# A change to a kernel

A Trainium2 kernel in raw Bass. Each change is traced through the code before it is run; then its result is given, and at the end why.

## The inputs

From the reference program:

~~~python
D_MODEL = 1024
BATCH = 1
SEQ = 256
DEPTH = 2
N_A_LAYERS = DEPTH // 2
N_B_LAYERS = DEPTH - N_A_LAYERS
QB = 128
DA_HEAD_DIM = 64
DA_HEADS = D_MODEL // (2 * DA_HEAD_DIM)
DA_QK = DA_HEADS * 2 * DA_HEAD_DIM
DA_V = DA_HEADS * 2 * DA_HEAD_DIM
DA_IN = 2 * DA_QK + DA_V + DA_V
LAMBDA_INIT = tuple(0.8 - 0.6 * math.exp(-0.3 * l) for l in range(N_A_LAYERS))
SB_HEAD_DIM = 64
SB_HEADS = D_MODEL // SB_HEAD_DIM
SB_W = SB_HEADS * SB_HEAD_DIM
SB_IN = SB_W + SB_W
ROPE_THETA = 500000.0
ROT_DIM = DA_HEAD_DIM // 4
RMS_EPS = 1e-6
N_AB_LAYERS = (DEPTH + 1) // 2
N_C_LAYERS = DEPTH // 2
M_HEADS = 4
M_QK_DIM = 64
M_V_DIM = 128
M_CHUNK = 64
GATE_SOFTCAP = 15.0
G_HEADS = 4
G_K_DIM = 128
G_V_DIM = 128
G_CHUNK = 64
SHORT_CONV = 4
C_HEADS = 8
C_K_DIM = D_MODEL // C_HEADS
C_V_DIM = D_MODEL // C_HEADS
C_CHUNK = 32
D_FF = 2816
FFN_CONV = 3
EPS = 1e-6
M_QK = M_HEADS * M_QK_DIM
M_V = M_HEADS * M_V_DIM
G_QK = G_HEADS * G_K_DIM
G_V = G_HEADS * G_V_DIM
def setup_inputs(seed=0):
    out = dict(first_inputs(seed))
    for name, value in second_inputs(seed + 1).items():
        if name != "x":
            out[name + "_2"] = value
    return out
def setup_inputs(seed=0):
    import zlib
    import numpy as np
    out = dict(_drawn_inputs(seed))
    spreads = {}
    factors = {'a_q_norm': 3.567,
     'a_k_norm': 3.083,
     'a_lk2': 8.0,
     'a_subln': 2.781,
     'kv_norm': 4.094,
     'b_norm': 3.904,
     'norm_gains_2': 3.275,
     'ab_m_norm_2': 8.0,
     'ab_g_a_log_2': 8.0,
     'ab_g_dt_bias_2': 3.098,
     'ab_g_norm_2': 8.0,
     'c_lb_logits_2': 8.0,
     'c_norm_2': 8.0,
     'ffn_conv_b_2': 8.0}
    for name, (base, spread) in spreads.items():
        noise = np.random.default_rng([zlib.crc32(name.encode()), seed]).standard_normal(out[name].shape)
        drawn = base * np.exp(spread * noise) if base else spread * noise
        out[name] = __import__('jax').numpy.asarray(drawn.astype(out[name].dtype))
    for name, factor in factors.items():
        out[name] = (out[name] * factor).astype(out[name].dtype)
    return out
~~~

## The kernel

This version passes the check below. Parts that the changes do not touch are left out, as marked.

~~~python
import itertools
import math
import numpy as np
import concourse.bass as bass
from concourse import mybir
F32 = mybir.dt.float32
F32R = mybir.dt.float32r
I32 = mybir.dt.int32
ALU = mybir.AluOpType
ACT = mybir.ActivationFunctionType
AX = mybir.AxisListType
P = 128
D = 1024
S = 256
ST = S // P
KT = D // P
NC = 512
EPS = 1e-6
# ... lines 19 to 22 left out
FT = D_FF // P
# ... lines 24 to 35 left out
def _rows():
# ... lines 37 to 44 left out
    for l in range(2):
        for i, name in enumerate(("tap0", "tap1", "tap2", "bias")):
# ... lines 47 to 49 left out
def _const():
    at = 0
    for name, n in [("causal_neg", P), ("cos", ST * ROT // 2), ("sin", ST * ROT // 2), ("upper", P),
                    ("after", P), ("sb_neg", P), ("neg_ones", P), ("ones", P), ("sb_bias", P), ("stack", 16),
# ... lines 54 to 60 left out
def constant_table():
# ... lines 62 to 70 left out
    put("ones", 1.0)
# ... lines 72 to 139 left out
def weight_pieces(a):
    pieces = []
    def quarter(w, col, i):
        pieces.append(w[i * PK * P:(i + 1) * PK * P, col:col + NC].reshape(PK, P, NC).transpose(1, 0, 2))
    def chunks(w, first, n):
        for c in range(n):
            for i in range(4):
                quarter(w, first + c * NC, i)
    def out(w, order=A_OUT):
        for c, i in order:
            quarter(w, c * NC, i)
# ... lines 151 to 188 left out
        self.queue, self.done, self.value = queue, nc.alloc_semaphore(f"{name}_done"), {}
# ... lines 190 to 192 left out
    def mark(self, *step):
        self.count += 1
        if step:
            self.value[step] = self.count
        return 1
    def also(self, *step):
        self.value[step] = self.count
    def wait_ge(self, other, *step):
        value = other.value.get(step, 1)
        if self.met.get(other.done.name, 0) < value:
            self.met[other.done.name] = value
            self.q.wait_ge(other.done, value)
def build(nc, a, out):
# ... lines 206 to 218 left out
    big = sb("big", 4 * ST * D)
# ... lines 220 to 238 left out
    psum = nc.alloc_psum_tensor("psum", [P, 8, NC], F32)
    def c_(name, lo=0, hi=None):
        at, n = CONST[name]
        return const[:, at + lo:at + (n if hi is None else hi)]
# ... lines 243 to 245 left out
    def view(buf, at, *dims):
        n = 1
        for d in dims:
            n *= d
        v = buf[:, at:at + n]
        if len(dims) == 1:
            return v
        names = "abcd"[:len(dims)]
        return v.rearrange(f"p ({' '.join(names)}) -> p {' '.join(names)}",
                           **{m: d for m, d in zip(names[1:], dims[1:])})
# ... lines 256 to 277 left out
    def act_hi():
# ... lines 279 to 285 left out
        act.q.activation(w_hi[i % SPLIT][:, :], raw[i % RAW][:, :], ACT.Copy).then_inc(act.done, act.mark("hi", i))
    def dve_lo():
        i = dve.turn
        dve.turn += 1
        if i >= n_pieces:
            return
        dve.wait_ge(act, "hi", i)
        dve.q.tensor_tensor(w_lo[i % SPLIT][:, :], raw[i % RAW][:, :], w_hi[i % SPLIT][:, :].bitcast(F32),
                            ALU.subtract).then_inc(dve.done, dve.mark("lo", i))
# ... lines 295 to 299 left out
    def mm(o, lhs, rhs, start=True, stop=True, loose=False):
        kw = {"skip_group_check": True} if loose else {}
        return pe.q.matmul(o, lhs, rhs, start=start, stop=stop, **kw)
# ... lines 303 to 307 left out
    def tr(o, src, n=P):
        return pe.q.transpose(o, src, ident[0:n, 0:n])
# ... lines 310 to 354 left out
    def token_products(n, i, t, src_t, bank):
        hi, lo = (view(w[n % SPLIT], 0, PK, NC) for w in (w_hi, w_lo))
        for kk in range(PK):
            k = i * PK + kk
            last = mm3(psum[:, bank, :], [v[:, k, t * P:(t + 1) * P] for v in src_t], (hi[:, kk, :], lo[:, kk, :]),
# ... lines 360 to 371 left out
    def act_token_half(name, c, dst, pair, norm=None):
        act.wait_ge(pe, "half0", name, c)
        scale = 1.0
        if norm:
            act.wait_ge(act, "rstd", norm, 0)
            scale = norm_rstd[norm][0]
        act.q.activation(dst[:, 0], psum[:, 2 * pair, :], ACT.Copy, scale=scale).then_inc(
# ... lines 379 to 387 left out
    def act_feature_half(name, c, dst, pair, scale=1.0):
        act.wait_ge(pe, "half0", name, c)
        act.q.activation(dst[:, 0:2, :], psum[:, 2 * pair, :].rearrange("p (f t) -> p f t", f=2), ACT.Copy,
                         scale=scale).then_inc(act.done, act.mark("ev", name, c))
    def dve_feature_half(name, c, dst, pair, scale=1.0):
        dve.wait_ge(pe, "half1", name, c)
        dve.q.tensor_scalar(dst[:, 2:4, :], psum[:, 2 * pair + 1, :].rearrange("p (f t) -> p f t", f=2), scale, None,
# ... lines 395 to 397 left out
    eps1, eps4, eps64 = tiny(1), tiny(1), tiny(1)
    def act_rstd(sums, n, dst, *step, eps=eps1):
        act.wait_ge(pool, "eps")
        act.q.activation(dst, sums, ACT.Ln, scale=1.0 / n, bias=eps).then_inc(act.done, act.mark("ln", *step))
        act.wait_ge(act, "ln", *step)
        act.q.activation(dst, dst, ACT.Exp, scale=-0.5).then_inc(act.done, act.mark("rstd", *step))
# ... lines 404 to 424 left out
    def pe_rms_row(name, bank, *free):
# ... lines 426 to 428 left out
        for t in range(ST):
            last = mm(psum[:, bank, t * P:(t + 1) * P], c_("ones"), rms_diag[:, t, :])
        last.then_inc(pe.done, pe.mark("rms_row", name))
    def dve_rms_row(name, bank):
        dve.wait_ge(pe, "rms_row", name)
        dve.q.tensor_copy(rms_row, psum[:, bank, 0:S]).then_inc(dve.done, dve.mark("rms_row", name))
    def dve_feature_rms(name, c, dst, pair, scale, norm):
        dve.wait_ge(dve, "rms_row", norm)
        for b in range(2):
            dve.wait_ge(pe, f"half{b}", name, c)
            dve.q.scalar_tensor_tensor(dst[:, 2 * b:2 * b + 2, :],
                                       psum[:, 2 * pair + b, :].rearrange("p (f t) -> p f t", f=2), scale,
                                       rms_row.unsqueeze(1).broadcast_to([P, 2, S]), ALU.mult, ALU.mult).then_inc(
                dve.done, dve.mark(EV[b], name, c))
    def pe_feature(name, src, kk, ready, bank=None):
        b = 4 + kk if bank is None else bank
        for step in ready:
            pe.wait_ge(*step)
        for j in range(2):
            for t in range(ST):
                last = tr(psum[:, b, (j * ST + t) * P:(j * ST + t + 1) * P],
# ... lines 450 to 453 left out
    def act_first_features(name, dst, gain):
        act.wait_ge(pe, "turned", name, 0)
        for k in range(2):
            act.q.activation(dst[0][:, k, :], x_turned(k), ACT.Copy, scale=gain(k)).then_inc(
# ... lines 458 to 464 left out
    def act_feature(name, kk, dsts, turned=None, bank=None):
        b = 4 + kk if bank is None else bank
        act.wait_ge(pe, "turned", turned or name, kk)
        for (hi, lo), gain in dsts:
            for j in range(2):
                last = act.q.activation(hi[:, 2 * kk + j, :], psum[:, b, j * S:(j + 1) * S], ACT.Copy,
                                        scale=gain(2 * kk + j) if gain else 1.0)
        last.then_inc(act.done, act.mark("hi", name, kk))
    def dve_feature(name, kk, dsts, bank=None):
        b = 4 + kk if bank is None else bank
# ... lines 475 to 566 left out
    def act_first_hi(half):
        act.q.wait_ge(arrived[0] if half else in_half, 16)
        cs = slice(half * NC, (half + 1) * NC)
        act.q.activation(w_hi[0][:, cs], raw[0][:, cs], ACT.Copy).then_inc(act.done, act.mark("first_hi", half))
# ... lines 571 to 612 left out
    def pool_start():
        pool.q.memset(warm, 1.0).then_inc(pool.done, pool.mark("warm"))
        pool.q.memset(eps1, EPS)
        pool.q.memset(eps4, 4 * EPS)
        pool.q.memset(eps64, DA_DIM * EPS).then_inc(pool.done, pool.mark("eps"))
# ... lines 618 to 652 left out
    proj = view(big, 0, ST, 4 * D)
# ... lines 654 to 689 left out
    def act_a_gates(c):
        for b in range(2):
            act.wait_ge(pe, f"half{b}", "A", c)
            act.q.activation(a_chunk(c)[:, b], psum[:, b, :], ACT.Silu, scale=norm_rstd["na"][b]).then_inc(
# ... lines 694 to 711 left out
    def pe_a_turn(c):
# ... lines 713 to 719 left out
        for t in range(ST):
            for j in range(4):
                last = tr(psum[:, b + t, j * P:(j + 1) * P], a_chunk(c)[:, t, j * P:(j + 1) * P])
# ... lines 723 to 735 left out
    def act_a_turned(c):
        act.wait_ge(pe, "A.turned", c)
        act.q.activation(a_feat(c)[:, :, 0:P], b4(A_TURN_BANK[c]), ACT.Copy, scale=qk_col[:, c % 2:c % 2 + 1]).then_inc(
# ... lines 739 to 782 left out
    def pe_a_mixed(h):
# ... lines 784 to 791 left out
        for j in range(3):
            last = tr(bt[:, j * P:(j + 1) * P], mixed[h % 2][:, j * P:(j + 1) * P])
# ... lines 794 to 807 left out
    def act_a_mixed(h):
# ... lines 809 to 811 left out
        act.q.activation(mixed_t[h % 2], bt[:, 0:3 * P], ACT.Copy).then_inc(act.done, act.mark("A.mixT", h))
    def act_a_probs(h):
# ... lines 814 to 817 left out
        for t in range(ST):
            for c in range(2):
                g = 2 * (h % 4) + c
                last = act.q.activation(probs[z][:, c, tile_cols[t]], sc[:, c, tile_cols[t]], ACT.Exp,
                                        bias=peak[z][:, t, c:c + 1], scale=qk_rstd[:, 2 * (h // 4), t, g:g + 1],
# ... lines 823 to 932 left out
    def act_a():
# ... lines 934 to 940 left out
        act.q.activation(ident_r[:, :], ident, ACT.Copy)
        act.q.activation(causal_r[:, :], c_("causal_neg"), ACT.Copy).then_inc(act.done, act.mark("A.causal"))
# ... lines 943 to 1016 left out
    def dve_a_parameters():
# ... lines 1018 to 1021 left out
        for i, (name, half) in enumerate((("cos", 0), ("sin", 1), ("sin", 0), ("cos", 1))):
            last = dve.q.tensor_tensor(
                turns[:, :, i], c_(name).rearrange("p (t d) -> p t d", t=ST).unsqueeze(1).broadcast_to([P, 2, ST, 8]),
# ... lines 1025 to 1117 left out
    bv_tok, b_gate = view(big, 0, ST, D), view(big, ST * D, KT, S)
    bo_t, by_t = view(big, 2 * ST * D, KT, S), normed[:, :, :].rearrange("p t (j s) -> p (t j) s", s=S)
# ... lines 1120 to 1137 left out
    def pe_b_quarter(n):
        if n < 16:
# ... lines 1140 to 1142 left out
            pe.also("B.quarter", n)
# ... lines 1144 to 1180 left out
    def pe_b_value(hp):
        i, bank = hp % 2, 2 + hp % 2
# ... lines 1183 to 1188 left out
        for c, r, vh in heads:
            mm(psum[r, bank, 0:S], bv_tok[:, 0, vh], stick[i][:, c, 0:S], True, False, True)
        for c, r, vh in heads:
            last = mm(psum[r, bank, P:S], bv_tok[:, 1, vh], stick[i][:, c, S:384], False, True, True)
# ... lines 1193 to 1196 left out
    def act_yb(kk):
        act.wait_ge(dve, "B.gated", YB_PART[kk])
        act.wait_ge(pe, "B.quarter", 12 + kk)
        act.q.activation(u2_t[0][:, yb_tiles(kk), :], by_t[:, yb_tiles(kk), :], ACT.Copy).then_inc(
# ... lines 1201 to 1206 left out
    def act_b_soft(hp):
# ... lines 1208 to 1213 left out
        act.q.activation(work[i], work[i], ACT.Exp, scale=-1.0).then_inc(act.done, act.mark("B.exp", hp))
        act.wait_ge(act, "B.exp", hp)
        act.q.activation(work[i], work[i], ACT.Ln, bias=1.0).then_inc(act.done, act.mark("B.ln", hp))
    def act_b_neg():
        act.q.wait_ge(in_const, 16)
        act.q.activation(sb_neg_r[:, :], c_("sb_neg"), ACT.Copy)
        act.q.activation(neg_ones_r[:, :], c_("neg_ones"), ACT.Copy)
        act.q.activation(sb_bias_r[:, :], c_("sb_bias"), ACT.Copy).then_inc(act.done, act.mark("B.neg"))
# ... lines 1222 to 1387 left out
                    dve_feature("nb2", 2, NB2)
                    dve_feature("nb2", 3, NB2)
                    dve_rms_row("nb", 2)
            dve_feature_rms("B", c, b_features(c), c % 2, b_scale(c), "nb")
            if c == 0:
                dve_lower_bounds()
        for n in b_quarters(0):
            dve_b_quarter(n)
        dve_b_plus(0)
        dve_b_soft(0)
        for n in b_quarters(1):
            dve_b_quarter(n)
        for step in range(2, HP + 1):
            if step >= 3:
                dve_b_out(step - 3)
            dve_b_plus(step - 1)
            dve_b_soft(step - 1)
            dve_b_quarter(6 + step)
            if step == 7:
                dve_b_gated(0)
        dve_b_out(6)
        dve_b_quarter(15)
        dve_yb(0)
        dve_yb(1)
        dve_feature_rms("B", 7, b_gates(7), 0, 1.0, "nb")
        dve_b_out(7)
        dve_b_gated(1)
        dve_b_gated(2)
        dve_lo()
        dve_lo()
        dve_yb(2)
        dve_yb(3)
        dve_lo()
        dve_gate_w()
        for _ in range(3):
            dve_lo()
        dve_add("Bo", 0)
        dve_lo()
        dve_feature("n00", 0, N00)
        dve_feature("n00", 1, N00)
        dve_lo()
        dve_add("Bo", 1)
    cv = feat
    v1 = view(big, 0, ST, M_HEADS, P + 1)
    o_gate = view(big, 1032, ST, NC)
    g_gate = view(big, 2056, ST, NC)
# ... lines 1434 to 1439 stand in the diff
    sq_qk = [normed[:, i, :].rearrange("p (f s) -> p f s", s=S) for i in range(2)]
    taps_out = sq_qk
    ym = normed
    gu, gu_f = view(scr, 0, 4, ST, P), view(scr, 0, 2, NC)
    kd, state = view(scr, 0, 4, P), view(scr, 512, 4, P)
    dg = view(scr, 1024, 8, P)
    attn = view(scr, 2048, 8, P)
    at_ = view(scr, 3072, 8, P)
    at_near, at_far = view(scr, 4096, 8, HB), view(scr, 4608, 8, HB)
    cm = [view(scr, 5120 + i * 512, 8, HB) for i in range(2)]
    v_new, rhs = view(scr, 4096, ST, 4, P), view(scr, 5120, ST, 4, P)
    xb = view(scr, 6144, 2, 2, 4, HB)
    o_raw = view(scr, 6144, ST, 4, P)
    xt = view(scr, 7168, 8, P)
    yy = view(scr, 8192, 8, HB)
    g_sq = view(scr, 8192, ST, 4, P)
    gq, gk, gv = cv[:, 4:8, :], cv[:, 8:12, :], cv[:, 12:16, :]
    g_tok, th = tiny(ST, 16), tiny(ST, 8)
    f_soft, a_pos, a_s, a_s2, a_log1, beta, gate, u_tok, a_tok, enm = [tiny(ST, 4) for _ in range(10)]
    ln_rk, rk, b_rk, eps_q = [tiny(ST, 4) for _ in range(4)]
    ea, eg, b_eg = tiny(4), tiny(4), tiny(4)
    den, nd = tiny(ST, 4), tiny(ST, 4)
    half_rstd = tiny(ST)
    id4 = ident.unsqueeze(1).broadcast_to([P, 4, P])
    LAST = len(LEVELS) - 1
    K_, Q_, V_, M_ = range(4)
    AB_PAIR = (0, 1, 0, 1, 0, 1, 1)
    def quad(buf, q):
        return buf[:, 4 * q:4 * q + 4, :]
    def b4(b):
        return psum[:, b, :].rearrange("p (j n) -> p j n", n=P)
    def level_mask(i):
        return c_("levels", i * HB, (i + 1) * HB)
    def row_bcast(rows_of, h, dst):
        rows = slice(64 * (h // 2), 64 * (h // 2) + 2)
        return mm(dst, c_("select", h * P, (h + 1) * P)[rows, :], rows_of[rows, :])
    HEAD_ROWS = 66
    def head_rows_out(bank, t, tokens):
        for at in (0, 64):
            last = mm(psum[at:at + 2, bank, t * P:(t + 1) * P], tokens[:, t, at // 32:at // 32 + 2], ident)
        return last
    def tok_heads(v):
        return v.rearrange("p (t h) -> p t h", t=ST)
    def over_heads(v):
        return v.unsqueeze(2).broadcast_to([P, 4, P])
    def ab_evicted(c):
# ... lines 1486 to 1491 left out
    def act_gate_w():
        act.q.wait_ge(in_gate_w, 16)
        act.wait_ge(dve, "B.gated", 2)
        act.q.activation(gate_both[:, :, 0, :], gate_w[:, :, :], ACT.Copy).then_inc(act.done, act.mark("AB.gate_w"))
# ... lines 1496 to 1511 left out
    def pe_gate_tokens():
        pe.wait_ge(dve, "AB.g_row")
        for t in range(ST):
            last = mm(psum[:, 5, t * 16:(t + 1) * 16], g_row[0:32, t * P:(t + 1) * P], c_("stack")[0:32, :])
# ... lines 1516 to 1524 left out
    def act_gates():
        act.wait_ge(dve, "AB.g_tok")
        act.q.preload_act_table_set("silu_and_others")
        act.q.activation(th, g_tok[:, :, 0:8], ACT.Tanh, scale=1.0 / 15.0).then_inc(act.done, act.mark("AB.tanh"))
        act.q.preload_act_table_set("natural_log_exp_and_others")
        act.wait_ge(act, "AB.tanh")
        act.q.activation(f_soft, th[:, :, 4:8], ACT.Exp, scale=-15.0).then_inc(act.done, act.mark("AB.f_exp"))
        act.q.activation(a_pos, g_tok[:, :, 8:12], ACT.Abs).then_inc(act.done, act.mark("AB.a_abs"))
        act.q.activation(beta, g_tok[:, :, 12:16], ACT.Exp, scale=-1.0).then_inc(act.done, act.mark("AB.b_exp"))
        act.wait_ge(act, "AB.a_abs")
        act.q.activation(a_pos, a_pos, ACT.Exp, scale=-1.0).then_inc(act.done, act.mark("AB.a_exp"))
# ... lines 1536 to 1538 left out
        act.q.activation(f_soft, f_soft, ACT.Ln, bias=1.0).then_inc(act.done, act.mark("AB.f_ln"))
# ... lines 1540 to 1570 left out
    def pe_u():
        pe.wait_ge(act, "AB.f_ln")
        pe.wait_ge(dve, "AB.g_row")
        mm(psum[:, 4, 0:4], c_("upper"), f_soft[:, 0, :])
        mm(psum[:, 4, 4:8], c_("ones"), f_soft[:, 0, :], True, False)
        mm(psum[:, 4, 4:8], c_("upper"), f_soft[:, 1, :], False, True).then_inc(pe.done, pe.mark("AB.u"))
    def dve_u():
        dve.wait_ge(pe, "AB.u")
        dve.q.tensor_copy(u_tok, tok_heads(psum[:, 4, 0:8])).then_inc(dve.done, dve.mark("AB.u"))
# ... lines 1580 to 1588 left out
    def dve_c_row():
        dve.wait_ge(pe, "AB.a_rows")
        dve.q.tensor_tensor_scan(c_row[0:HEAD_ROWS, :], c_("ones")[0:HEAD_ROWS, 0:1].broadcast_to([HEAD_ROWS, S]),
                                 psum[0:HEAD_ROWS, 5, 0:S], 0.0,
                                 ALU.mult, ALU.max).then_inc(dve.done, dve.mark("AB.c_row"))
    def pe_c_tokens():
        pe.wait_ge(dve, "AB.c_row")
        for t in range(ST):
            last = tr(psum[:, 4, t * P:t * P + HEAD_ROWS], c_row[0:HEAD_ROWS, t * P:(t + 1) * P], HEAD_ROWS)
# ... lines 1598 to 1606 left out
    CONV = {K_: (8, "conv_g", 12, 4), Q_: (4, "conv_g", 12, 0), V_: (12, "conv_g", 12, 8), M_: (0, "conv_m", 4, 0)}
# ... lines 1608 to 1612 left out
    def act_tap3(c):
        tiles, taps, stride, base = CONV[c]
        act.wait_ge(dve, "ev", "AB", c)
        for f in range(4):
            act.q.activation(cv[:, tiles + f, :], raw_cv[c % 2][:, f, :], ACT.Copy,
                             scale=col(taps, 3 * stride + base + f)).then_inc(act.done, act.mark("tap3", c, f))
    def dve_taps_of(c, fs):
        tiles, taps, stride, base = CONV[c]
        for tap in (2, 1, 0):
            back = 3 - tap
            for f in fs:
                if tap == 2:
                    dve.wait_ge(act, "tap3", c, f)
                else:
                    dve.wait_ge(dve, "tap", c, tap + 1, f)
                dst = cv[:, tiles + f, :]
                dve.q.scalar_tensor_tensor(dst[:, back:], raw_cv[c % 2][:, f, 0:S - back],
                                           col(taps, tap * stride + base + f), dst[:, back:], ALU.mult,
                                           ALU.add).then_inc(dve.done, dve.mark("tap", c, tap, f))
        dve.also("conv", c)
    def act_v_product(n):
        tiles, taps, stride, base = CONV[V_]
        if n < 2:
            act.wait_ge(pe, "AB.ss", n)
            act.wait_ge(act, "AB.sq", n)
        else:
            act.wait_ge(pool, "AB.add", 0)
        for f in range(4):
            last = act.q.activation(taps_out[n % 2][:, f, :], raw_cv[0][:, f, :], ACT.Copy,
                                    scale=col(taps, (2 - n) * stride + base + f))
        last.then_inc(act.done, act.mark("AB.product", n))
    def pool_v_add(n):
        pool.wait_ge(act, "AB.product", n)
        pool.wait_ge(act, "tap3", V_, 3)
        if n:
            pool.wait_ge(pool, "AB.add", n - 1)
        dst = gv[:, :, n + 1:]
        pool.q.tensor_tensor(dst, dst, taps_out[n % 2][:, :, 0:S - n - 1], ALU.add).then_inc(
            pool.done, pool.mark("AB.add", n))
        if n == 2:
            pool.also("conv", V_)
    def act_conv_silu(c):
        tiles = CONV[c][0]
        act.wait_ge(pool if c == V_ else dve, "conv", c)
        act.q.activation(cv[:, tiles:tiles + 4, :], cv[:, tiles:tiles + 4, :], ACT.Silu).then_inc(
            act.done, act.mark("cv", c))
    def act_sq(c):
        act.wait_ge(act, "cv", c)
        act.wait_ge(act, "square", "n00", c)
        act.q.activation(sq_qk[c], cv[:, CONV[c][0]:CONV[c][0] + 4, :], ACT.Square).then_inc(
            act.done, act.mark("AB.sq", c))
# ... lines 1664 to 1673 stand in the diff
        for i in range(2):
            last = mm(psum[:, 6 + i, :], c_("after"), gu_f[:, i, :])
        last.then_inc(pe.done, pe.mark("AB.gsum"))
    def pe_eg():
        pe.wait_ge(dve, "AB.gate")
        mm(psum[:, 5, 0:4], c_("upper"), gate[:, 1, :]).then_inc(pe.done, pe.mark("AB.eg"))
# ... lines 1680 to 1691 stand in the diff
        act.wait_ge(pe, "AB.gsum")
        act.wait_ge(act, "AB.ln_rk")
        for h in range(4):
            for t in range(ST):
                last = act.q.activation(dg[:, 2 * h + t, :], psum[:, 6 + h // 2, (h % 2) * S + t * P:][:, 0:P], ACT.Exp,
                                        bias=ln_rk[:, t, h:h + 1])
            if h % 2:
                last.then_inc(act.done, act.mark("AB.dg", h // 2))
    def dve_b_rk():
        dve.wait_ge(act, "AB.rk")
        dve.wait_ge(dve, "AB.beta")
        dve.q.tensor_tensor(b_rk, beta, rk, ALU.mult).then_inc(dve.done, dve.mark("AB.b_rk"))
        dve.wait_ge(act, "AB.eg")
        dve.wait_ge(dve, "AB.b_rk")
        dve.q.tensor_tensor(b_eg, b_rk[:, 1, :], eg, ALU.mult).then_inc(dve.done, dve.mark("AB.b_eg"))
    def pe_b_rows():
        pe.wait_ge(dve, "AB.b_rk")
        pe.wait_ge(dve, "AB.enm")
        for t in range(ST):
            last = head_rows_out(4, t, b_rk)
        last.then_inc(pe.done, pe.mark("AB.b_rows"))
    def dve_b_rows():
        dve.wait_ge(pe, "AB.b_rows")
        dve.q.tensor_copy(b_row[0:HEAD_ROWS, :], psum[0:HEAD_ROWS, 4, 0:S]).then_inc(dve.done, dve.mark("AB.b_row"))
    def pe_b_bcast():
        pe.wait_ge(dve, "AB.b_row")
        pe.wait_ge(act, "AB.dg", 0)
        pe.wait_ge(act, "AB.dg", 1)
        for h in (0, 2, 1, 3):
            last = row_bcast(b_row, h, psum[:, 6 + h // 2, (h % 2) * S:(h % 2 + 1) * S])
        last.then_inc(pe.done, pe.mark("AB.b_bcast"))
    def pe_kk():
        pe.wait_ge(act, "cv", K_)
        pe.wait_ge(act, "AB.rk")
        pe.wait_ge(act, "AB.eg")
        pe.wait_ge(dve, "AB.b_row")
        for j in range(8):
            last = mm(psum[:, 4 + j // 4, (j % 4) * P:(j % 4 + 1) * P], gk[:, j // 2, blk(j)], gk[:, j // 2, blk(j)])
            if j % 4 == 3:
                last.then_inc(pe.done, pe.mark("AB.kk", j // 4))
    def dve_at():
        for q in range(2):
            dve.wait_ge(act, "AB.dg", q)
            dve.wait_ge(pe, "AB.b_bcast")
            dve.q.tensor_tensor(quad(at_, q), quad(dg, q), b4(6 + q), ALU.mult).then_inc(
                dve.done, dve.mark("AB.at0", q))
            dve.wait_ge(pe, "AB.kk", q)
            dve.wait_ge(dve, "AB.at0", q)
            for dst, g, cols in ((at_near, 0, 0), (at_near, 1, 1), (at_far, 0, 1)):
                r, cols = halves[g], halves[cols]
                last = dve.q.tensor_tensor(quad(dst, q)[halves[side(q, g)]], quad(at_, q)[r, :, cols],
                                           b4(4 + q)[r, :, cols], ALU.mult)
            last.then_inc(dve.done, dve.mark("AB.at", q))
    def pe_kq():
        pe.wait_ge(act, "cv", Q_)
        for q in range(2):
            pe.wait_ge(dve, "AB.at0", q)
            for j in range(4 * q, 4 * q + 4):
                last = mm(psum[:, 6 + q, (j % 4) * P:(j % 4 + 1) * P], gk[:, j // 2, blk(j)], gq[:, j // 2, blk(j)])
            last.then_inc(pe.done, pe.mark("AB.kq", q))
    def pe_k_t():
        pe.wait_ge(dve, "AB.at", 1)
        for h in range(4):
            last = tr(psum[:, 5, h * P:(h + 1) * P], gk[:, h, 0:P])
        last.then_inc(pe.done, pe.mark("AB.k_t"))
    def dve_attn():
        for q in range(2):
            dve.wait_ge(pe, "AB.kq", q)
            dve.q.tensor_tensor(quad(attn, q), quad(dg, q), b4(6 + q), ALU.mult).then_inc(
                dve.done, dve.mark("AB.attn", q))
    def dve_kd():
        dve.wait_ge(pe, "AB.k_t")
        for h in range(4):
            last = dve.q.tensor_scalar(kd[:, h, :], psum[:, 5, h * P:(h + 1) * P], dg[:, 2 * h, P - 1:P], None, ALU.mult)
# ... lines 1766 to 1773 stand in the diff
    def x_(q, j):
        return xb[:, q, 0, j, :]
    def xt_(q, j):
        return xb[:, q, 1, j, :]
    def h4(b, half=0):
        return psum[:, b, 4 * HB * half:4 * HB * (half + 1)].rearrange("p (j n) -> p j n", n=HB)
# ... lines 1780 to 1786 stand in the diff
            last.then_inc(pe.done, pe.mark("AB.cm_t", q))
    def dve_level0():
        id64 = c_("ident64").unsqueeze(1).broadcast_to([P, 4, HB])
        for q in range(2):
            dve.wait_ge(pe, "AB.cm_t", q)
            dve.q.scalar_tensor_tensor(xb[:, q, 0], h4(4 + q), -1.0, id64, ALU.mult, ALU.add)
            dve.wait_ge(pool, "AB.cm", 0)
            if q == 0:
                last = dve.q.scalar_tensor_tensor(xb[:, q, 1], quad(cm[0], q), -1.0, id64, ALU.mult, ALU.add)
            else:
                for g in range(2):
                    r = halves[side(q, g)]
                    last = dve.q.scalar_tensor_tensor(xb[halves[g], q, 1], quad(cm[0], q)[r], -1.0, id64[r], ALU.mult,
                                                      ALU.add)
            last.then_inc(dve.done, dve.mark("AB.xx", 0, q))
    def pe_cx(i):
        if i < LAST:
            pe.wait_ge(pool, "AB.cm", i)
        for q in range(2):
            pe.wait_ge(dve, "AB.xx", i - 1, q)
        for j in range(4):
            for g in range(2) if i < LAST else (1,):
                for q in range(2):
                    if i < LAST:
                        r = halves[side(q, g)]
                        last = mm(h4(4 + q)[halves[g], j, :], cm[i % 2][r, 4 * q + j, :], x_(q, j)[r])
                    else:
                        r = halves[side(q, 0)]
                        last = mm(h4(4 + q)[HB:P, j, :], at_far[r, 4 * q + j, :], x_(q, j)[r])
        last.then_inc(pe.done, pe.mark("AB.cx", i, 1))
        pe.also("AB.cx", i, 0)
    def act_yy(i):
        g = slice(0, P) if i < LAST else halves[1]
        for q in range(2):
            act.wait_ge(pe, "AB.cx", i, q)
            act.q.activation(quad(yy, q)[g], h4(4 + q)[g], ACT.Copy).then_inc(act.done, act.mark("AB.yy", i, q))
    def pe_xy(i):
        for q in range(2):
            pe.wait_ge(act, "AB.yy", i, q)
            if i < LAST:
                pe.wait_ge(dve, "AB.attn", q)
        if i < LAST:
            for j in range(4):
                for g in range(2):
                    r = halves[g]
# ... lines 1832 to 1852 left out
    def act_xt():
        for q in range(2):
            act.wait_ge(dve, "AB.xx", LAST - 1, q)
        for g in halves:
            last = act.q.activation(xt.rearrange("p (q j) n -> p q j n", q=2)[g, :, :, g], xb[g, :, 1], ACT.Copy)
# ... lines 1858 to 1895 left out
    def act_dm():
        act.wait_ge(dve, "AB.dm")
        act.q.activation(dm, dm, ACT.Exp, scale=-1.0).then_inc(act.done, act.mark("AB.dm"))
    def dve_dm_causal():
        diag = dm.rearrange("p h (j n) -> p h j n", n=P)[:, :, 0:3:2, :]
        dve.wait_ge(act, "AB.dm")
        dve.q.tensor_tensor(diag, diag, c_("upper").unsqueeze(1).unsqueeze(1).broadcast_to([P, 4, 2, P]),
# ... lines 1903 to 1973 left out
    def dve_g_sums(t):
# ... lines 1975 to 1978 left out
        dve.wait_ge(dve, "AB.eps_q")
        dve.q.scalar_tensor_tensor(sums, sums, 1.0 / P, eps_q[:, t, :], ALU.mult, ALU.add).then_inc(
            dve.done, dve.mark("sums", "G", t))
    def act_g_rstd(t):
        rstd = head_rstd["G"][:, t, :]
        act.wait_ge(dve, "sums", "G", t)
        act.q.activation(rstd, head_sums["G"][:, t, :], ACT.Ln).then_inc(act.done, act.mark("ln", "G", t))
        act.wait_ge(act, "ln", "G", t)
        act.q.activation(rstd, rstd, ACT.Exp, scale=-0.5).then_inc(act.done, act.mark("rstd", "G", t))
# ... lines 1988 to 2000 left out
    def act_yab(kk):
        act_feature("yab", kk, [(u2_t, gain_of("m_norm"))], bank=YAB_BANK[kk])
    def dve_yab(kk):
        dve_feature("yab", kk, [(u2_t, gain_of("m_norm"))], YAB_BANK[kk])
    def pe_v_t():
        pe.wait_ge(act, "cv", V_)
        for t in range(ST):
            pe.wait_ge(dve, "AB.xx", LAST - 1, 1 - t)
            for h in range(4):
                last = tr(psum[:, 6 + t, h * P:(h + 1) * P], gv[:, h, t * P:(t + 1) * P])
# ... lines 2011 to 2027 left out
    def act_n(t):
        act.wait_ge(pe, "AB.n", t)
        act.wait_ge(pe, "AB.cx", LAST, 1)
        act.q.activation(v_new[:, t], b4(6), ACT.Copy).then_inc(act.done, act.mark("AB.n", t))
    def pe_state():
        pe.wait_ge(act, "AB.n", 0)
        pe.wait_ge(dve, "AB.v_beta", 1)
        for h in range(4):
            last = mm(psum[:, 7, h * P:(h + 1) * P], kd[:, h, :], v_new[:, 0, h, :])
# ... lines 2037 to 2041 left out
    def act_state():
        act.wait_ge(pe, "AB.state")
        act.q.activation(state, b4(7), ACT.Copy).then_inc(act.done, act.mark("AB.state"))
    def act_o0():
        act.wait_ge(pe, "AB.o", 0)
        act.q.activation(o_raw[:, 0], b4(4), ACT.Copy).then_inc(act.done, act.mark("AB.o", 0))
# ... lines 2048 to 2060 left out
    def pe_n1():
        pe.wait_ge(dve, "AB.rhs1")
        for h in range(4):
            last = mm(psum[:, 6, h * P:(h + 1) * P], xt[:, 2 * h + 1, :], rhs[:, 1, h, :])
        last.then_inc(pe.done, pe.mark("AB.n", 1))
    def pe_qs():
        for h in range(4):
            last = mm(psum[:, 7, h * P:(h + 1) * P], gq[:, h, P:S], state[:, h, :])
        last.then_inc(pe.done, pe.mark("AB.qs"))
    def dve_qs():
        dve.wait_ge(pe, "AB.qs")
        dve.q.tensor_tensor(o_raw[:, 1], b4(7), over_heads(eg), ALU.mult).then_inc(dve.done, dve.mark("AB.qs"))
    def pe_o1():
        pe.wait_ge(act, "AB.n", 1)
        pe.wait_ge(act, "AB.o", 0)
        for h in range(4):
            last = mm(psum[:, 4, h * P:(h + 1) * P], attn[:, 2 * h + 1, :], v_new[:, 1, h, :])
        last.then_inc(pe.done, pe.mark("AB.o", 1))
    def dve_o1():
        dve.wait_ge(pe, "AB.o", 1)
        dve.wait_ge(dve, "AB.qs")
        dve.q.tensor_tensor(o_raw[:, 1], o_raw[:, 1], b4(4), ALU.add).then_inc(dve.done, dve.mark("AB.o", 1))
    def pe_mix0(n):
        c, i = A_OUT[n]
        free = by_bank(ab_evicted(6)) if c else [[(dve, "yab", "lo", 0)], [(dve, "yab", "lo", 1)]]
        pe_quarter("mix0", c, i, "tokens", u2_t, "yab", c, *free)
    def pe_ab():
        def quarter(n, between=None):
            pe_ab_quarter(n // 4, n % 4, between)
        def pe_xy_and_rows():
            pe_xy(4)
            pe_cb()
        quarter(0)
        for kk in range(2, 4):
            pe_n00_feature(kk)
        quarter(1)
        pe_gate_rows()
        pe_rms_row("n00", 7, (dve, "n00", "lo", 3))
        quarter(2, pe_gate_tokens)
        quarter(3)
        pe_u()
        quarter(4)
        pe_a_rows()
        quarter(5)
        quarter(6)
        pe_gsum()
# ... lines 2107 to 2116 stand in the diff
        pe_b_bcast()
        pe_kk()
        quarter(12)
# ... lines 2120 to 2126 stand in the diff
        quarter(15)
        pe_xy(1)
        quarter(16, lambda: pe_cx(2))
        pe_xy(2)
        quarter(17)
        pe_cx(3)
        quarter(18)
        pe_xy(3)
        quarter(19)
        pe_cx(4)
        quarter(20, pe_xy_and_rows)
        pe_cx(5)
        quarter(21)
        pe_xy(5)
        pe_m_scores(0)
        quarter(22)
        pe_v_t()
        pe_m_values(0)
        pe_cx(6)
        quarter(23)
        pe_xy(6)
        pe_m_scores(1)
        quarter(24)
        pe_n0()
        pe_m_values(1)
        pe_state()
        quarter(25)
        pe_ks()
        pe_qs()
        quarter(26)
        pe_yab(0)
        pe_yab(1)
        pe_n1()
        quarter(27)
        pe_o1()
        for n in range(3):
            pe_mix0(n)
        pe_yab(2)
        pe_yab(3)
        for n in range(3, 6):
            pe_mix0(n)
        pe_last_quarters("mix0", 1, u2_t, "yab", 1)
    def act_ab():
        def table(name):
            act.q.preload_act_table_set({"ln": "natural_log_exp_and_others", "silu": "silu_and_others"}[name])
        act_hi()
        act_rms_tile("n00", "Bo", 0)
        act_feature("n00", 2, N00)
        act_feature("n00", 3, N00)
        act_hi()
        act_rms_tile("n00", "Bo", 1)
        act.wait_ge(act, "rstd", "n00", 1)
        for t in range(ST):
            last = act.q.activation(half_rstd[:, t:t + 1], norm_rstd["n00"][t], ACT.Copy, scale=0.5)
        last.then_inc(act.done, act.mark("AB.half_rstd"))
        act_hi()
        act_gates()
        act_hi()
        act_hi()
        act_hi()
        act_tap3(K_)
        act_hi()
        table("silu")
        act_hi()
        act_conv_silu(K_)
        act_sq(K_)
# ... lines 2193 to 2198 stand in the diff
        act_dg()
        act_enm()
        act_hi()
        table("silu")
        act_hi()
        act_conv_silu(Q_)
        act_sq(Q_)
        act_hi()
        act_tap3(V_)
        act_hi()
        act_v_product(0)
        act_hi()
        act_v_product(1)
        act_hi()
        act_yy(1)
        act_hi()
        act_tap3(M_)
        act_yy(2)
        act_hi()
        act_v_product(2)
        act_hi()
        act_yy(3)
        act_conv_silu(M_)
        act_hi()
        act.wait_ge(pe, "half0", "AB", 4)
        act.wait_ge(pool, "AB.v1")
        act.q.activation(v1[:, 0, :, 0:P], b4(0), ACT.Copy, scale=norm_rstd["n00"][0]).then_inc(
            act.done, act.mark("ev", "AB", 4))
        act_yy(4)
        act_hi()
        act_conv_silu(V_)
        table("ln")
        act_hi()
        act_yy(5)
        act_dm()
        table("silu")
        act_hi()
        act_xt()
        act_hi()
        act_yy(6)
        act_hi()
        act.wait_ge(act, "AB.half_rstd")
        for b in range(2):
            act.wait_ge(pe, f"half{b}", "AB", 5)
            act.q.activation(o_gate[:, b], psum[:, 2 + b, :], ACT.Tanh, scale=half_rstd[:, b:b + 1]).then_inc(
                act.done, act.mark(EV[b], "AB", 5))
# ... lines 2245 to 2258 left out
        for b in range(2):
            act.wait_ge(pe, f"half{b}", "AB", 6)
            act.q.activation(g_gate[:, b], psum[:, 2 + b, :], ACT.Silu, scale=norm_rstd["n00"][b]).then_inc(
                act.done, act.mark(EV[b], "AB", 6))
        table("ln")
        act_hi()
        act_g_rstd(0)
        act_g_square(1)
        act_hi()
        act_g_rstd(1)
        act_hi()
        act_hi()
        act_yab(2)
        act_yab(3)
        act_hi()
        act_hi()
        act_mix_first(0, "yab")
        act_hi()
        act_mix_end(0, "ab")
    def dve_ab():
        dve_lo()
        dve_feature("n00", 2, N00)
        dve_feature("n00", 3, N00)
        dve_lo()
        dve_rms_diag("n00")
        dve_lo()
        dve_gate_rows()
        dve_rms_row("n00", 7)
        dve_gate_tokens()
        dve_gates()
        dve_lo()
        dve_u()
        dve_ab_evict(K_)
        dve_lo()
        dve_taps_of(K_, range(2))
        dve_lo()
        dve_lo()
        dve_taps_of(K_, range(2, 4))
        dve_lo()
        dve_c_row()
        dve_lo()
        dve_ab_evict(Q_)
        dve_enm()
        dve_lo()
        dve_b_rk()
        dve_taps_of(Q_, range(2))
        dve_lo()
        dve_b_rows()
        dve_taps_of(Q_, range(2, 4))
        dve_lo()
        dve_at()
# ... lines 2310 to 2319 stand in the diff
        dve_xx(1)
        dve_lo()
        dve_taps_of(M_, range(2))
        dve_xx(2)
        dve_lo()
        dve_taps_of(M_, range(2, 4))
        dve_xx(3)
        dve.wait_ge(pe, "half1", "AB", 4)
        dve.wait_ge(pool, "AB.v1")
        dve.q.tensor_scalar(v1[:, 1, :, 0:P], b4(1), norm_rstd["n00"][1], None, ALU.mult).then_inc(
            dve.done, dve.mark("ev", "AB", 4))
        dve_lo()
        dve_lo()
        dve_xx(4)
        dve_lo()
        dve_dm()
        dve_lo()
        dve_dm_causal()
        dve_xx(5)
        dve_lo()
        dve_m_scores(0)
        dve_v_t()
        dve_lo()
        dve_m_out(0)
        dve_xt()
        dve_lo()
        dve_m_scores(1)
        dve_lo()
        dve_m_out(1)
        dve_m_gated()
        dve_m_sums()
        dve_ks()
        dve_m_heads()
        dve_lo()
        dve_qs()
        dve_lo()
        dve_yab(0)
        dve_yab(1)
        dve_g_sums(0)
        dve_o1()
        dve_g_gated(0)
        dve_g_gated(1)
        dve_g_heads(0)
        dve_g_sums(1)
        dve_lo()
        dve_g_heads(1)
# ... lines 2366 to 2375 left out
    def pool_ab():
# ... lines 2377 to 2381 left out
        pool.q.tensor_tensor(gu, c_("upper").unsqueeze(1).unsqueeze(1).broadcast_to([P, 4, ST, P]),
# ... lines 2383 to 2397 left out
        pool.q.tensor_tensor(attn, attn, c_("upper").unsqueeze(1).broadcast_to([P, 8, P]), ALU.mult).then_inc(
# ... lines 2399 to 2410 left out
    def act_mix_first(l, y):
# ... lines 2412 to 2416 left out
        act.q.activation(mix_part, mix_sums[:, 0, :], ACT.Identity, scale=1.0 / D, bias=eps1).then_inc(
# ... lines 2418 to 2423 left out
    def act_mix_end(l, name):
        rstd = post_rstd[name]
        act.wait_ge(act, "mix_part", l)
        for t in range(ST):
            act_mix_square(l, 1, t)
            act.wait_ge(act, "mix_sq", l, 1, t)
            act.q.activation(rstd[:, t:t + 1], mix_sums[:, 1, t:t + 1], ACT.Ln, scale=1.0 / D,
                             bias=mix_part[:, t:t + 1]).then_inc(act.done, act.mark("ln", name, t))
            act.wait_ge(act, "ln", name, t)
            act.q.activation(rstd[:, t:t + 1], rstd[:, t:t + 1], ACT.Exp, scale=-0.5).then_inc(
# ... lines 2434 to 2466 left out
    def pe_x_turn(norm, t, kk):
        for j in range(2):
            k = 2 * kk + j
            last = tr(x_turned(k)[:, t * P:(t + 1) * P], x_res[:, t, k * P:(k + 1) * P])
# ... lines 2471 to 2494 left out
    def pe_up(l, j, name):
        for part in range(2):
# ... lines 2497 to 2500 left out
            for group in ((0, 1, 2, 3),) if j else ((0, 1), (2, 3)):
# ... lines 2502 to 2506 left out
                for i in range(2):
                    for kk in group:
                        if part + kk // 2 == 0:
                            pe.wait_ge(dve, f"n{l}2", "lo", 0, kk)
                        k, bank = part * KT // 2 + kk, 2 * (j % 2) + i
                        mm(psum[:, bank, :], hi[:, i, kk, :], u_both[:, k, :, :].rearrange("p a s -> p (a s)"), k == 0,
                           False, True)
                for i in range(2):
                    for kk in group:
                        k, bank = part * KT // 2 + kk, 2 * (j % 2) + i
                        last = mm(psum[:, bank, 0:S], lo[:, i, kk, :], u_f[0][:, k, :], False, k == KT - 1, True)
            last.then_inc(pe.done, pe.mark("used", n))
        pe.also("up", l, j)
    def act_up(l, j):
        bank = 2 * (j % 2)
# ... lines 2522 to 2524 left out
        act.q.activation(up_sum[j % 2], psum[:, bank:bank + 2, 0:S], ACT.Copy).then_inc(act.done, act.mark("up", l, j))
    def dve_up_sum(l, j):
        bank = 2 * (j % 2)
        dve.wait_ge(act, "up", l, j)
        dve.q.tensor_tensor(up_sum[j % 2], psum[:, bank:bank + 2, S:2 * S], up_sum[j % 2], ALU.add).then_inc(
# ... lines 2530 to 2534 left out
    def act_taps(l, j):
# ... lines 2536 to 2538 left out
        for i in range(2):
            last = act.q.activation(conv[j % 2][:, i, :], up_sum[j % 2][:, i, :], ACT.Identity,
                                    scale=col(f"tap2_{l}", j + i * FT), bias=col(f"bias_{l}", j + i * FT))
# ... lines 2542 to 2564 left out
    def act_hid(l, j):
# ... lines 2566 to 2568 left out
        act.q.activation(hid[j % HIDDEN][0][:, :], prod[j % 2], ACT.Copy).then_inc(act.done, act.mark("hid", l, j))
# ... lines 2570 to 2735 left out
    whole = {1: scr[:, 0:2048], 2: big[:, 7168:8192]}
# ... lines 2737 to 2739 left out
    ci, cg = view(big, 0, ST, D), view(big, 2048, ST, D)
    att, att1 = view(big, 4096, 16, P), view(big, 6144, 8, P)
# ... lines 2742 to 2771 left out
    def act_c_ex(g):
        hs = heads_of(g)
        act.wait_ge(dve, "C.f", g)
        act.q.activation(ex[:, hs, :], fe[:, hs, :], ACT.Exp, scale=-1.0).then_inc(act.done, act.mark("C.ex", g))
    def act_c_ln(g):
        hs = heads_of(g)
        act.wait_ge(act, "C.ex", g)
        act.q.activation(rc[:, hs, :], ex[:, hs, :], ACT.Ln, bias=1.0).then_inc(act.done, act.mark("C.ln", g))
    def act_c_gates_end(g):
        hs = heads_of(g)
        act.wait_ge(act, "C.ln", g)
        act.q.activation(rc[:, hs, :], rc[:, hs, :], ACT.Exp, scale=-1.0).then_inc(act.done, act.mark("C.rc", g))
# ... lines 2784 to 2837 left out
    def dve_c_diag(g):
        dve.wait_ge(pe, "C.diag", g)
        dve.q.tensor_tensor(group_near(g), psum[:, c_bank(1, g), 0:8 * NEAR].rearrange("p (j n) -> p j n", n=NEAR),
                            c_("near_ident").unsqueeze(1).broadcast_to([P, 8, NEAR]), ALU.mult).then_inc(
# ... lines 2842 to 2895 left out
    def dve_c_kept(i, g):
# ... lines 2897 to 2903 left out
        mask = c_("near", 16 * i, 16 * (i + 1)).rearrange("p (b n) -> p b n", n=n)
# ... lines 2905 to 2907 left out
    def act_c_near(g):
        act.wait_ge(dve, "C.kept", FAR - 1, g)
        act.wait_ge(pool, "C.att0")
        for lo in range(0, P, NEAR):
            block = slice(lo, lo + NEAR)
            last = act.q.activation(group_att(g)[block, :, block], group_near(g)[block], ACT.Copy)
        last.then_inc(act.done, act.mark("C.near", g))
    def act_c_kept(i, g):
# ... lines 2916 to 2919 left out
        for b in range(P // (2 * n)):
            rows_in_block = slice(2 * n * b, 2 * n * b + n)
            last = act.q.activation(group_att(g)[rows_in_block, :, 2 * n * b + n:2 * n * (b + 1)],
                                    src[rows_in_block, :, b, :], ACT.Copy)
        last.then_inc(act.done, act.mark("C.kept", i, g))
    def act_c_att1(g):
        act.wait_ge(pe, "C.level", len(LEVELS), g)
        act.q.activation(att1[:, heads_of(g), :], b4(c_bank(len(LEVELS), g)), ACT.Copy).then_inc(
# ... lines 2928 to 2961 left out
    def act_c_gate(g):
        c = 6 + g
        for b in range(2):
            act.wait_ge(pe, f"half{b}", "C", c)
            act.q.activation(c_dst(c)[:, b], psum[:, 2 * (c % 2) + b, :], ACT.Silu, scale=norm_rstd["n10"][b]).then_inc(
# ... lines 2967 to 3174 left out
    for engine in (pe, act, dve, pool, sp):
# ... lines 3176 to 3192 left out
~~~

## The check

Each version is built for the chip and then run in the instruction-level simulator with its race detector on. The run must end, and the outputs must be finite and agree with the reference within bounds. A version can fail by a data race, a semaphore race, a deadlock, NaN or inf, wrong values, a read of memory that it has not written, or a refusal by the build. The simulator fills memory that was never written with NaN and refuses most reads of bytes that still belong to an earlier tile. The race detector takes semaphore waits and drains, with what follows from them, as order. Queue order serves between TensorE's matmuls and transposes, except in the row-tile case below; on another engine it does not order a compute instruction's write after an earlier compute instruction's read, whatever the distance. It also counts as data races, when nothing orders them, two engines on one PSUM bank and 32-partition quadrant, reads included; two matmuls from different row tiles of one tiling mode into one bank and quadrant; and two Pool instructions in which different Q7 cores both read or both write the same 16 partitions, the cores being counted from each operand's start partition. A wait on an engine's compute instruction covers its earlier compute instructions. Most reads of SBUF or PSUM bytes last written under another tensor's name are refused, padding included.

## Change 1, to the kernel above

~~~diff
--- before.py
+++ after.py
@@ -1434,6 +1434,7 @@
     gate_both = over_big("gate_both", 3080, KT, 2, 16)
     g_row = view(big, 3336, S)
     hm, m_sq = view(big, 3080, ST, 4, P), view(big, 4104, ST, 4, P)
+    ss_row = view(big, 3336, S)
     c_row, b_row = view(big, 5128, S), view(big, 5384, S)
     raw_cv = [view(big, 5896 + i * 1024, 4, S) for i in range(2)]
     dm = view(big, 5896, M_HEADS, 384)
@@ -1664,10 +1665,16 @@
     def pe_ss(c, bank, free):
         pe.wait_ge(act, "AB.sq", c)
         pe.wait_ge(*free)
+        for h in range(4):
+            last = mm(psum[32 * h:32 * h + 32, bank, S:2 * S], c_("ones", 0, 32), sq_qk[c][:, h, :])
+        last.then_inc(pe.done, pe.mark("AB.ss", c))
+    def pe_ss_tokens(c, bank):
+        pe.wait_ge(*((dve, "AB.eps_row") if c else (act, "AB.ln_ss")))
         for t in range(ST):
-            for h in range(4):
-                last = mm(psum[:, bank, 8 + t * 4 + h:9 + t * 4 + h], sq_qk[c][:, h, t * P:(t + 1) * P], c_("ones", 0, 1))
-        last.then_inc(pe.done, pe.mark("AB.ss", c))
+            last = tr(psum[:, bank, S + t * P:S + (t + 1) * P], ss_row[:, t * P:(t + 1) * P])
+        last.then_inc(pe.done, pe.mark("AB.ss_tok", c))
+    def ss_tokens(bank):
+        return psum[:, bank, S:2 * S].rearrange("p (t h i) -> p t h i", t=ST, h=4)[:, :, :, 0]
     def pe_gsum():
         pe.wait_ge(pool, "AB.gu")
         pe.wait_ge(dve, "rms_row", "n00")
@@ -1680,12 +1687,13 @@
     def act_eg():
         act.wait_ge(pe, "AB.eg")
         act.q.activation(eg, psum[:, 5, 0:4], ACT.Exp).then_inc(act.done, act.mark("AB.eg"))
-    def act_rk():
+    def act_ln_ss():
         act.wait_ge(pe, "AB.ss", K_)
         act.wait_ge(pool, "eps")
-        act.q.activation(ln_rk, tok_heads(psum[:, 5, 8:16]), ACT.Ln, bias=eps1).then_inc(act.done, act.mark("AB.ln_ss"))
-        act.wait_ge(act, "AB.ln_ss")
-        act.q.activation(ln_rk, ln_rk, ACT.Copy, scale=-0.5).then_inc(act.done, act.mark("AB.ln_rk"))
+        act.q.activation(ss_row, psum[:, 5, S:2 * S], ACT.Ln, bias=eps1).then_inc(act.done, act.mark("AB.ln_ss"))
+    def act_rk():
+        act.wait_ge(pe, "AB.ss_tok", K_)
+        act.q.activation(ln_rk, ss_tokens(5), ACT.Copy, scale=-0.5).then_inc(act.done, act.mark("AB.ln_rk"))
         act.wait_ge(act, "AB.ln_rk")
         act.q.activation(rk, ln_rk, ACT.Exp).then_inc(act.done, act.mark("AB.rk"))
     def act_dg():
@@ -1766,8 +1774,11 @@
         last.then_inc(dve.done, dve.mark("AB.kd"))
     def dve_eps_q():
         dve.wait_ge(pe, "AB.ss", Q_)
-        dve.q.tensor_scalar(eps_q, tok_heads(psum[:, 4, 8:16]), EPS, P * EPS, ALU.add, ALU.mult).then_inc(
-            dve.done, dve.mark("AB.eps_q"))
+        dve.q.tensor_scalar(ss_row, psum[:, 4, S:2 * S], EPS, P * EPS, ALU.add, ALU.mult).then_inc(
+            dve.done, dve.mark("AB.eps_row"))
+    def dve_eps_q_tokens():
+        dve.wait_ge(pe, "AB.ss_tok", Q_)
+        dve.q.tensor_copy(eps_q, ss_tokens(4)).then_inc(dve.done, dve.mark("AB.eps_q"))
     halves = (slice(0, HB), slice(HB, P))
     def side(q, g):
         return 1 - g if q else g
@@ -1780,7 +1791,8 @@
     def pe_cm_t():
         pe.wait_ge(pool, "AB.cm", 0)
         for q in range(2):
-            pe.wait_ge(dve, *(("AB.kd",) if q else ("AB.eps_q",)))
+            if q:
+                pe.wait_ge(dve, "AB.kd")
             for j in range(4):
                 for g in halves:
                     last = mm(h4(4 + q)[g, j, :], cm[0][g, 4 * q + j, :], ident[g, g])
@@ -2107,10 +2119,11 @@
         quarter(7)
         quarter(8)
         pe_c_tokens()
-        quarter(9)
         pe.wait_ge(dve, "AB.c_row")
         pe_eg()
         pe_ss(K_, 5, (dve, "AB.c_row"))
+        quarter(9)
+        pe_ss_tokens(K_, 5)
         quarter(10)
         pe_b_rows()
         quarter(11)
@@ -2120,7 +2133,7 @@
         pe_kq()
         pe_ss(Q_, 4, (dve, "AB.at", 0))
         pe_k_t()
-        quarter(13)
+        quarter(13, lambda: pe_ss_tokens(Q_, 4))
         pe_cm_t()
         quarter(14)
         pe_cx(1)
@@ -2193,6 +2206,7 @@
         act_hi()
         table("ln")
         act_hi()
+        act_ln_ss()
         act_tap3(Q_)
         act_rk()
         act_eg()
@@ -2310,10 +2324,11 @@
         dve_lo()
         dve_ab_evict(V_)
         dve_attn()
-        dve_lo()
         dve_eps_q()
+        dve_lo()
         dve_kd()
         dve_level0()
+        dve_eps_q_tokens()
         dve_lo()
         dve_lo()
         dve_ab_evict(M_)
~~~

### Trace

1. The diff, hunk by hunk.
 - Hunk 1 adds `ss_row = view(big, 3336, S)`, floats 3336 to 3591 of `big`. That is `g_row`'s place, inside `hm` (3080 to 4103).
 - Hunk 2: `pe_ss` now writes four 32-row blocks into columns 256:512 of the bank. `pe_ss_tokens` transposes `ss_row` into the same columns and marks `AB.ss_tok`. `ss_tokens` is a strided view of them.
 - Hunk 3 splits `act_rk` into `act_ln_ss` (writes `ss_row` from bank 5) and `act_rk` (reads the tokens).
 - Hunk 4 splits `dve_eps_q` into a row write (`AB.eps_row`) and `dve_eps_q_tokens` (reads bank 4, marks `AB.eps_q`).
 - Hunk 5: `pe_cm_t` drops its wait on `AB.eps_q` for q=0.
 - Hunks 6 and 7, on PE: eg and ss(K) move before quarter 9, tokens(K) follow it, and tokens(Q) go inside quarter 13.
 - Hunk 8: `act_ln_ss` goes before `act_tap3(Q_)`.
 - Hunk 9, on DVE: `dve_eps_q` moves before one `dve_lo`, and `dve_eps_q_tokens` follows `dve_level0`.

2. Storage of `ss_row`. Is `g_row` still being read? PE reads it in `pe_gate_tokens`, far before `pe_ss(K_)`. `act_ln_ss` waits for `AB.ss` of K, which covers that read. For Q, DVE writes `ss_row` after `dve.wait_ge(pe, "AB.ss", Q_)`. That mark is later on PE than the transposes of K, and PE had waited for `AB.ln_ss`, so both the ACT write and the PE read are ordered. The `hm` writers on DVE come later (`dve_m_out`), after `dve_eps_q_tokens` has waited for `AB.ss_tok` of Q. All of these are views of `big`, so no name changes. Closed.

3. Legality and values of `pe_ss`. lhsT is [128, 32] of ones and rhs is [128, 256]. The output is 32 partitions from 0, 32, 64 and 96, one column tile each, and 256 fp32 fit the bank. The Trainium skill allows column tiles at those four starts. `first_mm` clears only the bits of the written quadrant, and no sum is open there. The four blocks fill all 128 partitions with copies of head h's sums. After the transpose, column t*128 + 32h holds head h, and `[:, :, :, 0]` with h=4 selects exactly those: shape [P, 2, 4], matching `ln_rk` and `eps_q`. The formulas are unchanged. Closed.

4. Bank 5 for K. PE writes columns 0:4 (`AB.eg`), then ss. ACT reads in `act_ln_ss` after `AB.ss`. PE transposes after `AB.ln_ss` (K_ is 0, so the `else` arm applies). ACT then waits for `AB.ss_tok` before `act_rk` and `act_eg`. Columns 0:4 survive, since the transposes touch 256:512. `dve_c_row`'s read precedes, by the wait on `AB.c_row`. Later `pe_kk` waits for `AB.rk` and `AB.eg`. Closed.

5. Can the early ss(K) or its tokens deadlock? `act_sq(K_)` stands after the eighth `act_hi` of `act_ab`, and `act_ln_ss` after the tenth. Call the first one piece a, and let piece i need piece i−SPLIT used. The tenth then needs quarter a+9−SPLIT, and quarter 10 now stands behind tokens(K), hence behind `act_ln_ss`. So a ≤ SPLIT is required. The passing order supplies it: `act_yy(1)` follows the sixteenth `act_hi`, and `pe_xy(1)`, which awaits it, precedes quarter 16, so a+15−SPLIT ≤ 15. The slot wait itself is in a left-out line. With that bound the eighth needs at most quarter 7, so ss(K) is reachable too. On DVE, `dve_c_row` comes after eight `dve_lo` calls and does not need the tokens. No cycle shows.

6. Bank 4 for Q, up to `pe_cm_t`. `pe_kk` filled it, `dve_at` q=0 reads it, and `pe_ss(Q_, 4, (dve, "AB.at", 0))` waits. `dve_eps_q` reads after `AB.ss`. `pe_ss_tokens` waits for `AB.eps_row`, then overwrites columns 256:512. `pe_cm_t` q=0 writes columns 0:256. Does dropping the wait for q=0 expose a DVE read here? The only earlier read is closed by `AB.eps_row`. `dve_eps_q_tokens` stands after `dve_level0`, whose q=0 and q=1 parts wait for `AB.cm_t`, so its read follows all of `pe_cm_t`. Closed for `pe_cm_t`, and the token columns are not overwritten.

7. What writes bank 4 next? `pe_cx(1)`, after quarter 14: `mm(h4(4 + q)[halves[g], j, :], ...)`. For q=0 that is bank 4, columns 0:256, all four quadrants. Its printed waits are `pool.AB.cm 1` and `pe.wait_ge(dve, "AB.xx", 0, q)`. On DVE the order is `dve_level0` (marks xx 0,0 then xx 0,1), then `dve_eps_q_tokens`: `dve.q.tensor_copy(eps_q, ss_tokens(4))`. The wait on xx 0,1 covers DVE up to `dve_level0` only. The copy comes after that mark, and no printed PE wait names `AB.eps_q` any more. Columns differ (0:256 against 256:512), but the Trainium skill's PSUM page says any two engines in one bank and quadrant collide, disjoint columns included.

8. Does quarter 14 order it by accident, through its wait for DVE's lo of piece 14? That needs the position of this lo. Let b be the AB quarter made by the first `dve_lo` of `dve_ab`. Counting the calls: twelve before `dve_at`, the 13th before `dve_ab_evict(V_)`, the 14th now after `dve_eps_q`, the 15th and 16th after `dve_eps_q_tokens`, the 17th after xx(1), the 18th after xx(2). If b were 0, quarter 14 would need the 15th and the copy would be covered. But `dve_xx(3)` stands after the 18th and takes the result of `pe_xy(3)`, which PE issues after quarter 18. So lo of quarter 18 must be among the first 18 calls: b+17 ≥ 18, so b ≥ 1. Then quarter 14's lo is at latest the 14th call, before `dve_kd`. The accident does not occur.

9. Could `AB.cm` 1 from Pool carry the order? Its waits are in left-out lines. `cm[1]` is a second buffer made from masked `at_near`, and what it needs from DVE precedes `dve_level0`; only a wait on `AB.eps_q` or a later DVE mark would help, and no use by Pool of `eps_q` is printed. ACT gives `pe_cx(1)` nothing either: `act_yy(1)` comes after it.

10. Remaining places. `eps_q`'s consumer `dve_g_sums` waits for `AB.eps_q` on DVE, so the values arrive. Moving `dve_eps_q` before the 14th `dve_lo` needs only PE work up to ss(Q), which precedes quarter 13. No cycle.

11. Weighing. K's path, the storage and the values close. What stays open is bank 4: the DVE copy of the Q tokens against PE's `pe_cx(1)`, both released by `AB.xx` 0,1, with nothing printed between them. The detector goes by waits, so it should report this even if the copy usually finishes during quarter 14. The forecast is a PSUM bank conflict; the residue of doubt is Pool's unseen waits.

Verdict before the run: it fails with a data race (chance of passing: 14 in 100).

### Result

The version failed with a data race.

~~~text
PsumBankConflict: PSUM bank conflict (core 0): PE WRITE(psum) and the earlier DVE READ(psum) both use PSUM bank 4, partitions 0-31, and nothing orders them: the earlier instruction is DVE instruction #422 and engine PE is only synchronized with DVE instructions through #421.
Prior Instruction I-9030 : DVE TensorCopy out=[dt.float32@small_set+785:[[1024, 128], [1, 8]]] in=[dt.float32@psum_set+2304:[[4096, 128], [32, 8]]]  update:S[dve_done]++1
Current Instruction I-2302 :  PE Matmult wait:S[dve_done]>=353 out=[dt.float32@psum_set+2048:[[4096, 64], [1, 64]]] in=[dt.float32@scr_set+6144:[[13312, 64], [1, 64]], dt.float32@scr_set+5632:[[13312, 64], [1, 64]]] start_tensor_calc=True stop_tensor_calc=True tile_size=(64, 64) tile_position=(0, 0) 
~~~

## Trying a fix

Step 7 found this fault. DVE #422 is the copy in `dve_eps_q_tokens` (psum_set+2304, bank 4, columns 256 on); I-2302 is the first matmul of `pe_cx(1)` (psum_set+2048). Its wait, dve_done>=353, reaches #421 only, so `pe_cx(1)` needs a wait on `AB.eps_q`.

~~~diff
--- before.py
+++ after.py
@@ -1817,4 +1817,6 @@
         for q in range(2):
             pe.wait_ge(dve, "AB.xx", i - 1, q)
+        if i == 1:
+            pe.wait_ge(dve, "AB.eps_q")
         for j in range(4):
             for g in range(2) if i < LAST else (1,):
~~~

`AB.eps_q` is marked by the copy itself, so every bank 4 write of `pe_cx(1)` now follows that read. No cycle comes with it: the copy needs `AB.ss_tok` of Q, which PE marks inside quarter 13, and the `AB.xx` marks that PE already awaits, with no `dve_lo` between. Storage and values stay as traced. The remaining doubt is a later fault in left-out lines that this stop hid; it weighs little. Chance of passing: 90 in 100.

The patched version passed the check.

The run confirms that a wait on `AB.eps_q` closes the conflict and that no other fault follows in the check; the patched version was not run on a chip. The patch cures the fault. It gives up only the overlap of the copy with `pe_cx(1)`, and the change stays whole: `pe_cm_t` at q=0 still starts without that wait, since its writes come before the copy. The code shows no other place to mend.

## Why change 1 failed

The rule that decides the case is the check's: accesses of two engines to one PSUM bank and 32-partition quadrant must be ordered by waits or drains and what follows from them, even for disjoint columns. The Trainium skill's PSUM page states the same hazard.

Before the change, `dve_eps_q()` read bank 4 ahead of `dve_kd()`, and `pe_cm_t` waited for `AB.eps_q`, so the later `pe_cx(1)` was covered too.

On a chip an overlap raises `PSUM_COLLISION` and can corrupt the read, so harm is possible; no chip run shows it.

The trace in hindsight. The forecast was right. Step 7 decided it: the wait on xx 0,1 "covers DVE up to `dve_level0` only", which the message bears out. Step 11 is wrong in one phrase: `AB.xx` 0,1 releases `pe_cx(1)` alone. The copy waits for `AB.ss_tok` of Q and stands after that mark in DVE's queue, so the conclusion holds.

Steps 5, 8 and 9 leaned on left-out lines: the slot wait, the body of `dve_xx`, and Pool's waits for `AB.cm`. The failing run settles what 8 and 9 had to decide, since neither quarter 14 nor Pool brought PE as far as the copy. Steps 5 and 10, which saw no cycle, are supported by the patched version, which passed with the same order on K's path and the same place for `dve_eps_q`.

To carry over. When a read of a PSUM bank is moved past the instruction whose mark releases that bank's next writer, or a wait on that read is dropped, check that each later access by another engine to the same bank and quadrant is still ordered after the read, by its own wait or through an earlier one, even where the columns are disjoint.
